# A change to a kernel

A Trainium2 kernel in raw Bass. Each change is traced through the code before it is run; then its result is given, and at the end why.

## The inputs

From the reference program:

~~~python
D_MODEL = 1024
BATCH = 1
SEQ = 1024
DEPTH = 1
DEC_BATCH = 8
DEC_SEQ = 1
PAST_LEN = 2048
PAGE_SIZE = 128
HEAD_DIM = 64
N_HEADS_SB = 8
SB_WIDTH = N_HEADS_SB * HEAD_DIM
SB_BLOCK = 128
SB_BIAS_INIT = -6.0
DIL_CONFIGS = ((128, 1), (512, 4), (2048, 16))
N_DIL_GROUPS = len(DIL_CONFIGS)
HEADS_PER_GROUP = 4
DIL_GROUP_WIDTH = HEADS_PER_GROUP * HEAD_DIM
DIL_WIDTH = N_DIL_GROUPS * DIL_GROUP_WIDTH
IN_SPLITS = (SB_WIDTH,) * 3 + (DIL_WIDTH,) * 3 + (D_MODEL,) * 2
IN_WIDTH = sum(IN_SPLITS)
ROPE_THETA = 10000.0
RMS_EPS = 1e-6
N_EXPERTS = 64
N_EXPERT_GROUPS = 8
TOPK_GROUPS = 4
TOP_K = 8
D_EXPERT = 256
D_SHARED = 256
ROUTED_SCALE = 2.5
MOE_BLOCK_PROMPT = 128
MOE_BLOCK_SAMPLE = 8
kernel_name = 'hybrid_stickbreak_dilated_moe_step'
F32 = jnp.float32
_drawn_inputs = setup_inputs
def setup_inputs(seed: int = 0) -> dict:
    key = jax.random.key(seed)
    ks = iter(jax.random.split(key, 32))
    def nrm(shape, scale=1.0):
        return jax.random.normal(next(ks), shape, jnp.float32) * scale
    def gain(shape):
        return 1.0 + nrm(shape, 0.02)
    n_pages = PAST_LEN // PAGE_SIZE
    n_used = DEC_BATCH * n_pages
    n_pool = n_used + max(1, n_used // 4)
    inp = {}
    inp['x_prompt'] = nrm((BATCH, SEQ, D_MODEL))
    inp['x_sample'] = nrm((DEC_BATCH, DEC_SEQ, D_MODEL))
    inp['cache_sb_kv'] = nrm((DEPTH, n_pool, PAGE_SIZE, 2, N_HEADS_SB, HEAD_DIM))
    inp['page_table'] = jax.random.permutation(next(ks), n_pool)[:n_used].reshape(DEC_BATCH, n_pages).astype(jnp.int32)
    for g, (win, _) in enumerate(DIL_CONFIGS):
        inp['cache_win%d_kv' % g] = nrm((DEPTH, DEC_BATCH, min(win, PAST_LEN), 2, HEADS_PER_GROUP, HEAD_DIM))
    inp['norm1_g'] = gain((DEPTH, D_MODEL))
    inp['w_in'] = nrm((DEPTH, D_MODEL, IN_WIDTH), D_MODEL ** -0.5)
    inp['qn_g'] = gain((DEPTH, HEAD_DIM))
    inp['kn_g'] = gain((DEPTH, HEAD_DIM))
    inp['sb_bias'] = SB_BIAS_INIT + nrm((DEPTH, N_HEADS_SB), 0.1)
    inp['w_br_a'] = nrm((DEPTH, SB_WIDTH, D_MODEL), SB_WIDTH ** -0.5)
    inp['w_br_b'] = nrm((DEPTH, DIL_GROUP_WIDTH, D_MODEL), DIL_GROUP_WIDTH ** -0.5)
    inp['w_out'] = nrm((DEPTH, D_MODEL, D_MODEL), D_MODEL ** -0.5)
    inp['norm2_g'] = gain((DEPTH, D_MODEL))
    inp['w_router'] = nrm((DEPTH, D_MODEL, N_EXPERTS), D_MODEL ** -0.5)
    inp['router_bias'] = nrm((DEPTH, N_EXPERTS), 0.01)
    inp['w_e_gate'] = nrm((DEPTH, N_EXPERTS, D_MODEL, D_EXPERT), D_MODEL ** -0.5)
    inp['w_e_up'] = nrm((DEPTH, N_EXPERTS, D_MODEL, D_EXPERT), D_MODEL ** -0.5)
    inp['w_e_down'] = nrm((DEPTH, N_EXPERTS, D_EXPERT, D_MODEL), D_EXPERT ** -0.5)
    inp['w_s_gate'] = nrm((DEPTH, D_MODEL, D_SHARED), D_MODEL ** -0.5)
    inp['w_s_up'] = nrm((DEPTH, D_MODEL, D_SHARED), D_MODEL ** -0.5)
    inp['w_s_down'] = nrm((DEPTH, D_SHARED, D_MODEL), D_SHARED ** -0.5)
    return inp
def setup_inputs(seed=0):
    import zlib
    import numpy as np
    out = dict(_drawn_inputs(seed))
    spreads = {}
    factors = {'qn_g': 3.554, 'kn_g': 3.178}
    for name, (base, spread) in spreads.items():
        noise = np.random.default_rng([zlib.crc32(name.encode()), seed]).standard_normal(out[name].shape)
        drawn = base * np.exp(spread * noise) if base else spread * noise
        out[name] = __import__('jax').numpy.asarray(drawn.astype(out[name].dtype))
    for name, factor in factors.items():
        out[name] = (out[name] * factor).astype(out[name].dtype)
    return out
~~~

## The kernel

This version passes the check below. Parts that the changes do not touch are left out, as marked.

~~~python
import math
from contextlib import ExitStack
import numpy as np
import concourse.bass as bass
from concourse import mybir
ALU = mybir.AluOpType
ACT = mybir.ActivationFunctionType
F32 = mybir.dt.float32
F32R = mybir.dt.float32r
I32 = mybir.dt.int32
AX_X = mybir.AxisListType.X
P = 128
D = 1024
S = 1024
NS = 8
T = S + NS
NT = S // P + 1
# ... lines 18 to 20 left out
HD = 64
SBH = 8
SBW = SBH * HD
WIN = (128, 512, 2048)
DIL = (1, 4, 16)
NG = 3
GH = 4
GW = GH * HD
DW = NG * GW
KC = D // P
E = 64
# ... lines 32 to 34 left out
TOPK = 8
DE = 256
BLK = 160
QT = 4
TURN = 2
NBLK = -(-((T * TOPK + E * (BLK - 1)) // BLK) // TURN) * TURN
# ... lines 41 to 46 stand in the diff
GATE_W0 = GATE_H0 + KC * S + SBW
def gate_loads(nc, a, sc):
    w_in = [nc.alloc_semaphore(name=f"g_w_in{i}") for i in range(GATE_RING)]
    h_in = [nc.alloc_semaphore(name=f"g_h_in{i}") for i in range(len(GATE_PIECES))]
    br_in = nc.alloc_semaphore(name="g_br_in")
# ... lines 52 to 66 left out
OUT_EARLY = 2
def out_piece(turned, c):
    flat = turned[:, :, :].rearrange("p a b -> p (a b)")
    at = GATE_W0 + (c + 1) * KC * P if c < OUT_EARLY else c * D
    return flat[:, at:at + D]
# ... lines 72 to 83 left out
def build(nc, a, o):
# ... lines 85 to 89 left out
    scratch = dict(
        ht=dram("ht_scratch", [P, KC * T]),
        samp=dram("samp_scratch", [NS, 3 * SBW + 3 * DW]),
        dv=dram("dv_scratch", [S, DW]),
# ... lines 94 to 97 left out
        x2=dram("x2_scratch", [T + BLK, D]),
        sz=dram("sz_scratch", [P, NS * NPAGES * SBH]),
        h2=dram("h2_scratch", [T + BLK, D]),
        table=dram("table_scratch", [(E * -(-T // BLK) + 1) * BLK, 2], I32),
    )
    with ExitStack() as ctx:
        sb = lambda name, shape, dt=F32: ctx.enter_context(nc.sbuf_tensor(name, shape, dt))
        held = []
        def semaphore(name):
            held.append(nc.alloc_semaphore(name=name))
            return held[-1]
        scratch["semaphore"] = semaphore
        scratch["gate"] = gate_loads(nc, a, scratch)
        ident = sb("ident", [P, P])
        expert_row = sb("expert_row", [1, NBLK + 1], I32)
        slot_info = sb("slot_info", [P, NBLK, 4], I32)
        with ExitStack() as attention:
            turned = attention.enter_context(nc.sbuf_tensor("turned", [P, 20, S], F32))
            phase_project(nc, a, o, scratch, ident, turned)
            branches = ctx.enter_context(ExitStack())
            odT = branches.enter_context(nc.sbuf_tensor("odT", [P, GW // P, T], F32))
            phase_windows(nc, a, o, scratch, ident, turned, odT)
            oT = branches.enter_context(nc.sbuf_tensor("oT", [P, SBH // 2, T], F32))
            phase_stick(nc, a, o, scratch, ident, turned, oT, odT)
            nc.clear_and_free_semaphores(held)
# ... lines 123 to 130 stand in the diff
    items = plan_projection()
    NI = len(items)
    NSTAGE = 4
    w_view = a["w_in"][0].rearrange("(p c) n -> p c n", c=KC)
# ... lines 135 to 141 left out
    CHUNK_AT.update({4 * NT + t: 3 * NT + n for n, t in enumerate((0, 2, 4, 6, 7))})
# ... lines 143 to 146 left out
    with ExitStack() as ctx:
        sb = lambda name, shape, dt=F32: ctx.enter_context(nc.sbuf_tensor(name, shape, dt))
        sem = sc["semaphore"]
# ... lines 150 to 158 left out
        pages = sb("pages", [1, NS * NPAGES], I32)
# ... lines 160 to 177 left out
        sin_gain = sb("sin_gain", [P, 2, NT, HD])
        pP = ctx.enter_context(nc.psum_tensor("pP", [P, 4, 512], F32))
        pH = ctx.enter_context(nc.psum_tensor("pH", [P, D], F32))
        pT = ctx.enter_context(nc.psum_tensor("pT", [P, 2, 512], F32))
# ... lines 182 to 235 left out
        def stores(i):
# ... lines 237 to 241 left out
            if n in (1, 2):
                dst = (sb_prompt[0, 0, r0:r0 + P, n - 1] if t < NT - 1 else sb_sample[0, :, 0, n - 1])
                out.append((dst.rearrange("s h d -> s (h d)"), 0, SBW))
            if n >= 3:
                for half in range(items[i]["w"] // GW):
                    part, g = divmod(2 * (n - 3) + half, NG)
# ... lines 248 to 260 left out
        with nc.Block() as block:
            @block.sync
            def _(sp):
                def load_x(t):
                    m = rows_of(t)
                    src = a["x_prompt"][0, t * P:t * P + P] if t < NT - 1 else a["x_sample"][:, 0]
                    sp.dma_start(xin[:m, t % 2, :], src).then_inc(x_in[t % 2], 16)
                def load_keys(n):
# ... lines 269 to 273 left out
                    for j in range(GP):
                        pg = sp.value_load(pages[0:1, n * GP + j:n * GP + j + 1], min_val=0, max_val=n_pool - 1)
                        sp.dma_start(kbuf[:, n % NKB, j, :], pool_kv[bass.ds(pg, 1), :, 0, :].rearrange("n p d -> (n p) d")).then_inc(k_in[n % NKB], 16)
# ... lines 277 to 279 left out
                sp.dma_start(ident[:, :], a["ident"]).then_inc(ident_in, 16)
# ... lines 281 to 294 left out
                for i in range(NI):
                    t = items[i]["t"]
                    if plan[i]:
# ... lines 298 to 302 left out
                        for dst, c0, w in plan[i]:
                            sp.dma_start(dst, stage[:m, i % NSTAGE, c0:c0 + w]).then_inc(stored[i % NSTAGE], 16)
# ... lines 305 to 340 left out
            def _(act):
# ... lines 342 to 346 left out
                def split_w(u):
# ... lines 348 to 354 left out
                    act.activation(w_hi(u), w_raw(u), ACT.Copy).then_inc(w_hi_ready, 1)
                def square(t):
# ... lines 357 to 360 left out
                    act.activation(rms[:m, t:t + 1], ss[:m, t:t + 1], ACT.Sqrt, scale=1.0 / D, bias=eps[:m, :]).then_inc(rms_ready, 1)
                def take_hT(t):
# ... lines 363 to 367 left out
                    act.activation(rawT(t), pH[:, :].rearrange("p (c t) -> p c t", t=P)[:, :, :m], ACT.Copy).then_inc(raw_ready, 1)
                    act.wait_ge(raw_ready, t + 1)
                    act.activation(hT_hi[:, :, t * P:t * P + m], rawT(t), ACT.Copy).then_inc(hi_ready, 1)
# ... lines 371 to 381 left out
                for i in range(NI + 3):
# ... lines 383 to 388 left out
                    if 0 <= j < NI and items[j]["normed"]:
                        m = rows_of(items[j]["t"])
                        act.wait_ge(sqr_used, n_normed[j + 1])
                        act.activation(hrms[:m, :], hss[:m, :], ACT.Sqrt, scale=1.0 / HD, bias=eps[:m, :]).then_inc(hrms_ready, 1)
# ... lines 393 to 399 left out
                    if i < NI:
# ... lines 401 to 409 left out
                        scale = HD ** -0.5 if items[i]["n"] == 0 else 1.0
                        act.activation(stage[:m, i % NSTAGE, :w], pP[:m, i % 4, :w], ACT.Copy, scale=scale).then_inc(stage_ready, 1)
                    j = i - 3
                    if j >= 0 and items[j]["turned"]:
# ... lines 414 to 419 left out
                        act.activation(turned[:, TURN_BASE[n]:TURN_BASE[n] + 4, t * P:(t + 1) * P],
                                       pT[:, n_turned[j] % 2, :].rearrange("p (c t) -> p c t", t=P),
                                       ACT.Copy).then_inc(turn_copied, 1)
# ... lines 423 to 425 left out
                def chain(ins):
                    steps[0] += 1
                    ins.then_inc(dve_step, 1)
                    dve.wait_ge(dve_step, steps[0])
# ... lines 430 to 570 left out
def phase_stick(nc, a, o, sc, ident, turned, oT, odT):
    QC = 512
    R = 2
# ... lines 574 to 602 left out
    def at(i, step):
# ... lines 604 to 607 left out
    with ExitStack() as ctx:
        sb = lambda name, shape, dt=F32: ctx.enter_context(nc.sbuf_tensor(name, shape, dt))
        sem = sc["semaphore"]
# ... lines 611 to 614 left out
        before = sb("before", [P, P])
# ... lines 616 to 636 left out
        top = sb("top_late", [P, NM, GH])
# ... lines 638 to 688 left out
        with nc.Block() as block:
# ... lines 690 to 820 left out
            def _(pool):
# ... lines 822 to 830 left out
                for i in range(TICKS):
                    if i < NI:
# ... lines 833 to 840 left out
                        dst, old, s_ = later[:, kk], later[:, 1 - kk], soft[:, i % R]
# ... lines 842 to 855 left out
                    if 0 <= i - PART < len(PARTS):
# ... lines 857 to 859 left out
                        if g < NG:
                            rows = comb[:, t, g, :GW].rearrange("p (h d) -> p h d", d=HD)
# ... lines 862 to 1020 left out
def phase_windows(nc, a, o, sc, ident, turned, odT):
# ... lines 1022 to 1026 left out
    for part in range(2):
# ... lines 1028 to 1034 left out
    PR = 8
# ... lines 1036 to 1055 left out
    with ExitStack() as ctx:
        sb = lambda name, shape, dt=F32: ctx.enter_context(nc.sbuf_tensor(name, shape, dt))
        sem = sc["semaphore"]
# ... lines 1059 to 1067 left out
        top = sb("top", [P, GH])
# ... lines 1069 to 1071 left out
        part = sb("part", [P, NG, GW])
# ... lines 1073 to 1090 left out
        pT = ctx.enter_context(nc.psum_tensor("pT_d", [P, GH * 2 * P], F32))
        pO = ctx.enter_context(nc.psum_tensor("pO_d", [P, 2, 512], F32))
        pM = ctx.enter_context(nc.psum_tensor("pM_d", [P, 512], F32))
# ... lines 1094 to 1138 left out
        with nc.Block() as block:
            @block.sync
            def _(sp):
# ... lines 1142 to 1144 left out
                for i in range(NI + 4):
                    if i < NI:
# ... lines 1147 to 1150 left out
                        for k in range(it["nk"]):
                            rows = token_rows(sc["dv"][:, g * GW:(g + 1) * GW], it, it["b"] - it["nk"] + 1 + k)
# ... lines 1153 to 1168 left out
                    if i == PACK[1] + 1:
                        sp.wait_ge(s_packed_ready, 1)
                        for g in range(NG):
                            sp.dma_start(sc["od"][g, S:T, :], s_packed[:, g, :]).then_inc(s_packed_out, 16)
# ... lines 1173 to 1176 left out
            def _(pe):
                def sample_values(groups):
                    for g in groups:
                        for h in range(GH):
                            for s in range(NS):
                                dst = pM[:NS, g % 2 * GW:(g % 2 + 1) * GW]
# ... lines 1183 to 1186 left out
                for i in range(-1, STEPS):
# ... lines 1188 to 1231 left out
                    if i == ZT - 1:
                        pe.wait_ge(z_ready, NU)
                        pe.transpose(pM[:NR, :P], z[:, :], ident[:, :]).then_inc(zt_psum, 1)
                    if i == ZM:
                        pe.wait_ge(se_ready, 1)
                        pe.transpose(pM[:, :NR], zt[:, :P], ident[:NR, :NR]).then_inc(e_psum, 1)
# ... lines 1238 to 1255 left out
            def _(act):
                for i in range(STEPS):
# ... lines 1258 to 1267 left out
                    if 0 <= j < NI:
# ... lines 1269 to 1272 left out
                        act.activation(eT[:, j % 2, :GH * nk * P], pT[:, :GH * nk * P], ACT.Copy).then_inc(eT_ready, 1)
                    j = i - 2
                    if 0 <= j < NI:
# ... lines 1276 to 1278 left out
                        act.activation(flat_o[:, j % 2, :], pO[:, j % 2, :GW], ACT.Copy).then_inc(flat_o_ready, 1)
# ... lines 1280 to 1286 left out
                    for t in tile_at(i, TURN_M):
                        m = rows_of(t)
                        act.wait_ge(mixed_psum, t + 1)
                        act.activation(odT[:, :, t * P:t * P + m], pM[:, :2 * P].rearrange("p (c t) -> p c t", c=2)[:, :, :m],
                                       ACT.Copy).then_inc(odT_ready, 1)
            @block.vector
            def _(dve):
                steps = [0]
                def chain(ins):
                    steps[0] += 1
                    ins.then_inc(step, 1)
                    dve.wait_ge(step, steps[0])
# ... lines 1299 to 1310 left out
                for i in range(STEPS):
                    if i < NI:
# ... lines 1313 to 1323 left out
                        for h in range(GH):
                            last = dve.tensor_tensor_reduce(e[:, i % ER, h, :nk * P], pS[:, h % 2, h // 2, :nk * P], mask, op0=ALU.add, op1=ALU.max,
                                                            scale=1.0, scalar=-BIG, accum_out=packed[:, i % PR, GW + h:GW + h + 1])
# ... lines 1327 to 1389 left out
            def _(pool):
# ... lines 1391 to 1397 left out
                def mix(t):
# ... lines 1399 to 1406 left out
                    pool.tensor_tensor(part[:m, 0, :], part[:m, 0, :], part[:m, 1, :], ALU.add).then_inc(part_step, 1)
# ... lines 1408 to 1410 left out
                    pool.tensor_tensor(mixed[:m, t % 2, :], part[:m, 0, :], part[:m, 2, :], ALU.add).then_inc(mixed_ready, 1)
                for s in range(NS):
# ... lines 1413 to 1415 left out
                    for g in range(NG):
                        rows = caches[g][0, s].rearrange("(p r) a h d -> p r (a h d)", r=DIL[g])[:, 0, :]
                        pool.dma_start(keys[:, s % NB, g * GW:(g + 1) * GW], rows[:, :GW]).then_inc(kq_in[s % NB], 16)
                for s in range(NS):
                    for g in range(NG):
                        rows = caches[g][0, s].rearrange("(p r) a h d -> p r (a h d)", r=DIL[g])[:, 0, :]
                        pool.dma_start(vals[:, s, g, :], rows[:, GW:]).then_inc(vals_in, 16)
# ... lines 1423 to 1429 left out
def phase_gate(nc, a, o, sc, turned, oT, odT):
# ... lines 1431 to 1438 left out
    with ExitStack() as ctx:
        sb = lambda name, shape, dt=F32: ctx.enter_context(nc.sbuf_tensor(name, shape, dt))
        sem = sc["semaphore"]
# ... lines 1442 to 1462 left out
        with nc.Block() as block:
# ... lines 1464 to 1500 left out
            def _(act):
                def split(m):
# ... lines 1503 to 1505 left out
                    act.activation(w_hi[:, m % RW], w_raw[:, m % RW], ACT.Copy).then_inc(w_hi_ready, 1)
                def split_h(piece):
                    n, c0, c1 = PIECES[piece]
                    act.wait_ge(h_in[piece], 16)
                    act.activation(hT_hi[:, c0:c1, n * NC:(n + 1) * NC], h_raw[:, n, c0:c1, :], ACT.Copy).then_inc(h_hi_ready, 1)
                def move_windows(s):
                    for g in range(NG):
                        src = caches[g][0, s].rearrange("w a h d -> (w a h d)")[2 * GW:]
                        dst = win_s[g][0, s].rearrange("w a h d -> (w a h d)")[:(WIN[g] - 1) * 2 * GW]
                        act.dma_start(dst.rearrange("(p n) -> p n", p=P), src.rearrange("(p n) -> p n", p=P)).then_inc(copies_out, 16)
# ... lines 1516 to 1568 left out
def expert_buffers(turned):
    flat = turned[:, :, :].rearrange("p a b -> p (a b)")
    w = flat[:, :6 * KC * DE].rearrange("p (r k n) -> p r k n", r=2, k=3)
    at = 2 * KC * T
    rows = [flat[:, at:at + D]]
    at += D + DE // P * D
    tail = [flat[:, at + r * (D // QT):at + (r + 1) * (D // QT)] for r in range(2)]
    at = KC * T + 4 * D + DE // P * T
    rows.append(flat[:, at:at + D])
    at = 6 * KC * DE
    y = flat[:, at:at + D]
    y_tail = flat[:, at + D:at + D + D // QT]
    return w, rows, tail, y, y_tail
# ... lines 1582 to 1588 stand in the diff
    CAP = -(-T // BLK)
    FILL = E * CAP // QT
    EXTRA = E * CAP
    NP = NT - 1
    QW = D // QT
    tile_of = lambda u: u - 1 if u else NT - 1
    first_row = lambda u: tile_of(u) * P
    rows_at = lambda u: rows_of(tile_of(u))
# ... lines 1597 to 1602 left out
    x2 = late[:, 2 * D:4 * D].rearrange("p (n d) -> p n d", d=D)
    at = 4 * D
    hid = late[:, at:at + NF * T].rearrange("p (f t) -> p f t", f=NF)
    at += NF * T
    silu = late[:, at:at + 2 * NC].rearrange("p (n t) -> p n t", n=2)
    up = late[:, at + 2 * NC:at + 4 * NC].rearrange("p (n t) -> p n t", n=2)
    at += 4 * NC
    table = late[:NBLK, at:at + 2 * BLK].bitcast(I32)
    tablef = late[:NBLK, at + 2 * BLK:at + 3 * BLK]
# ... lines 1612 to 1614 left out
    at = D + NF * D
    picked = spare[:, at:at + TOPK * E].rearrange("p (k e) -> p k e", e=E)
    tail_rows = spare[:NBLK, at + TOPK * E:at + TOPK * E + P]
# ... lines 1618 to 1621 left out
    with ExitStack() as ctx:
        sb = lambda name, shape, dt=F32: ctx.enter_context(nc.sbuf_tensor(name, shape, dt))
        sem = sc["semaphore"]
# ... lines 1625 to 1643 left out
        before = sb("before_r", [P, P])
# ... lines 1645 to 1647 left out
        tokid = sb("tokid", [P, NT], I32)
        turn_first = sb("turn_first", [P, NBLK // TURN])
        stride = sb("stride_row", [P, E])
        base = sb("base_row", [P, E])
# ... lines 1652 to 1667 left out
        dest = sb("dest", [P, NT * TOPK], I32)
        pairs = sb("token_weight", [P, NT * TOPK, 2], I32)
        pair_weight = pairs[:, :, 1].bitcast(F32)
        count = sb("count", [P, E])
        nblk = sb("nblk", [P, E])
        end = sb("end", [P, E])
        hit = sb("hit", [P, E])
        eb = sb("eb", [P, 6])
# ... lines 1676 to 1681 stand in the diff
        pR = ctx.enter_context(nc.psum_tensor("pR", [P, 512], F32))
        pP = ctx.enter_context(nc.psum_tensor("pP_r", [P, 512], F32))
        pC = pP[:, E:2 * E]
        w_in = sc["out_w_in"]
# ... lines 1686 to 1698 left out
        y_ready = sem("o_y_ready")
# ... lines 1700 to 1737 left out
        with nc.Block() as block:
            @block.sync
            def _(sp):
# ... lines 1741 to 1743 left out
                for dst, src in ((before[:, :], a["before"]), (ones[:, :], a["ones"]), (earlier[:, :, :], a["earlier"]),
                                 (number[:, :], a["number"]), (tokid[:, :], a["tokid"]), (turn_first[:, :], a["turn_first"]),
                                 (rbias[:, :], a["router_bias"].broadcast_to([P, E]))):
                    sp.dma_start(dst, src).then_inc(consts_in, 16)
# ... lines 1748 to 1750 left out
                sp.dma_start(sc["x2"][T:, :].rearrange("(p n) d -> p n d", n=5), zero.unsqueeze(1).broadcast_to([BLK // 5, 5, D])).then_inc(zero_out, 16)
                sp.wait_ge(fill_set, 1)
                sp.dma_start(by_block[:EXTRA, :].rearrange("(n b) x -> b n x", n=QT), fill.unsqueeze(1).broadcast_to([FILL, QT, 2 * BLK])).then_inc(fill_out, 16)
                sp.dma_start(by_block[EXTRA:EXTRA + 1, :], fill[0:1, :]).then_inc(fill_out, 16)
                for t in range(NT + 1):
                    if t < NT:
# ... lines 1757 to 1759 left out
                        src = a["x_prompt"][0, first_row(t):first_row(t) + P] if t else a["x_sample"][:, 0]
                        sp.dma_start(x[:m, t % 2, :], src).then_inc(x_in[t % 2], 16)
                    if t == 1:
                        for k, name in enumerate(("w_s_gate", "w_s_up")):
                            sp.dma_start(wgu[:, k, :, :], a[name][0].rearrange("(p c) f -> p c f", c=KC)).then_inc(ws_in, 16)
                        sp.wait_ge(y_ready, 2)
# ... lines 1766 to 1776 left out
                sp.wait_ge(y_ready, NT)
                for t in range(NT):
                    sp.dma_start(x1_row(t), sc["x1"][t * P:t * P + rows_of(t), :]).then_inc(xs_in, 16)
                for t in range(NT):
                    m = rows_of(t)
                    sp.wait_ge(x2_ready, t + 1)
                    sp.dma_start(sc["x2"][t * P:t * P + m, :], x2[:m, t % 2, :]).then_inc(x2_out[t % 2], 16)
# ... lines 1784 to 1786 left out
            def _(pool):
# ... lines 1788 to 1802 left out
                pool.indirect_dma_start(table, None, by_block, bass.IndirectOffsetOnAxis(ap=where[:NBLK, 0:1], axis=0)).then_inc(table_in, 16)
# ... lines 1804 to 1808 left out
                pool.indirect_dma_start(e_rows[0], None, sc["h2"], bass.IndirectOffsetOnAxis(ap=slot_info[:, 0, 0:1], axis=0)).then_inc(e_rows_in[0], 16)
                pool.indirect_dma_start(e_tail[0], None, sc["h2"].rearrange("t (q n) -> (t q) n", q=QT),
                                        bass.IndirectOffsetOnAxis(ap=slot_info[:, 0, 1:2], axis=0)).then_inc(e_rows_in[0], 16)
                pool.wait_ge(hid_ready, NGU)
                pool.nop(nofuse=True)
                pool.indirect_dma_start(e_rows[1], None, sc["h2"], bass.IndirectOffsetOnAxis(ap=slot_info[:, 1, 0:1], axis=0)).then_inc(e_rows_in[1], 16)
                pool.indirect_dma_start(e_tail[1], None, sc["h2"].rearrange("t (q n) -> (t q) n", q=QT),
                                        bass.IndirectOffsetOnAxis(ap=slot_info[:, 1, 1:2], axis=0)).then_inc(e_rows_in[1], 16)
            @block.tensor
            def _(pe):
                def out_chunk(t, c):
# ... lines 1820 to 1824 left out
                    if c == KC - 1:
                        last.then_inc(y_ready, 1)
                def decode_chunk(c):
# ... lines 1828 to 1830 left out
                    if c == KC - 1:
                        last.then_inc(y_ready, 1)
# ... lines 1833 to 1905 left out
                pe.matmul(pR[0:1, :NBLK], eb[:NBLK, 1:2], ident[:NBLK, :NBLK], start=True, stop=True).then_inc(eb_psum, 1)
# ... lines 1907 to 1911 left out
                pe.transpose(pT[:, 3 * P:3 * P + NBLK], tail_weight, ident[:NBLK, :NBLK]).then_inc(table_psum, 1)
# ... lines 1913 to 1924 left out
            def _(act):
                def high_mix(i):
                    if i >= 2:
                        act.wait_ge(y_ready, i)
                    act.activation(mix_hi[:, i % 2, :, :], mixT[:, :, i * P:i * P + P], ACT.Copy).then_inc(mhi_ready, 1)
                def gate(i):
# ... lines 1931 to 1934 left out
                    act.activation(up[:, i % 2, :], pG[:, i % 2, 1, :NC], ACT.Copy).then_inc(silu_ready, 1)
                high_mix(0)
                for c in range(KC):
                    act.wait_ge(w_in[c], 16)
                    act.activation(wo_hi[:, c, :], wo[c], ACT.Copy).then_inc(whi_ready, 1)
                high_mix(1)
                act.wait_ge(set_up, 2)
                for b in range(NT + 2):
                    if b < NT:
# ... lines 1944 to 1953 left out
                        act.activation(rms[:m, b:b + 1], ss[:m, b:b + 1], ACT.Sqrt, scale=1.0 / D, bias=eps[:m, :]).then_inc(rms_ready, 1)
# ... lines 1955 to 1957 left out
                    if 0 <= u < NT:
                        m = rows_at(u)
                        act.wait_ge(h2T_psum, u + 1)
                        act.activation(h2T[:, :, first_row(u):first_row(u) + m], pT[:, :].rearrange("p (c t) -> p c t", t=P)[:, :, :m], ACT.Copy).then_inc(h2T_ready, 1)
# ... lines 1962 to 1980 left out
            def _(dve):
                steps = [0]
                def chain(ins):
                    steps[0] += 1
                    ins.then_inc(step, 1)
                    dve.wait_ge(step, steps[0])
                bc = lambda ap, shape: ap.broadcast_to(shape)
                def low_mix(i):
                    dve.wait_ge(mhi_ready, i + 1)
                    if i >= 2:
                        dve.wait_ge(y_ready, i)
# ... lines 1992 to 2038 left out
                def count_blocks():
# ... lines 2040 to 2047 left out
                    dve.tensor_scalar(kept, past, float(E - 1), None, ALU.min).then_inc(eb_ready, 1)
# ... lines 2049 to 2055 left out
                    dve.tensor_scalar(where[:, :], row, float(EXTRA), None, ALU.add).then_inc(where_ready, 1)
                    chain(dve.tensor_scalar(turn_used[:, :], turn_first[:, :], end[:, E - 1:E], None, ALU.is_lt))
                    chain(dve.tensor_reduce(turns[:, :], turn_used[:, :], AX_X, ALU.add))
                    dve.tensor_scalar(expert_row[0:1, NBLK:], turns[0:1, :], -2.0, None, ALU.add).then_inc(row_ready, 1)
# ... lines 2060 to 2080 left out
                for b in range(NT + 4):
# ... lines 2082 to 2087 left out
                    if b < NT:
                        m = rows_at(b)
                        dve.wait_ge(y_ready, b + 1)
# ... lines 2091 to 2112 left out
                for q in range(QT):
                    dve.tensor_copy(tail_weight[:, q * (BLK - P):(q + 1) * (BLK - P)], slot_weight[:, P:])
                    last = dve.tensor_scalar(tail_rows[:, q * (BLK - P):(q + 1) * (BLK - P)], tablef[:, P:], float(QT), float(q), ALU.mult, ALU.add)
                last.then_inc(tablef_ready, 1)
                dve.wait_ge(eb_psum, 1)
                dve.tensor_copy(expert_row[0:1, :NBLK], pR[0:1, :NBLK]).then_inc(row_ready, 1)
                hidden(NGU - 1)
                dve.wait_ge(table_psum, 1)
                dve.tensor_copy(slot_info[:, :, 0], pT[:, :NBLK]).then_inc(slots_ready, 1)
                dve.tensor_copy(slot_info[:, :, 1], pT[:, P:P + NBLK]).then_inc(slots_ready, 1)
                dve.tensor_copy(slot_info[:, :, 2].bitcast(F32), pT[:, 2 * P:2 * P + NBLK]).then_inc(slots_ready, 1)
                dve.tensor_copy(slot_info[:, :, 3].bitcast(F32), pT[:, 3 * P:3 * P + NBLK]).then_inc(slots_ready, 1)
                for t in range(NT):
                    m = rows_of(t)
                    dve.wait_ge(shared_ready, t + 1)
                    if t == 0:
                        dve.wait_ge(xs_in, 16 * NT)
# ... lines 2130 to 2138 stand in the diff
    QW = D // QT
    JC = KC // QT
    LAG = 2
    FQ = DE // QT
    assert QT * TAIL == P
    h2_quarters = sc["h2"].rearrange("t (q n) -> (t q) n", q=QT)
    x2_quarters = sc["x2"].rearrange("t (q n) -> (t q) n", q=QT)
    w, rows, tail, y, y_tail = expert_buffers(turned)
    w_in, rows_in = sc["expert_in"]
    with ExitStack() as ctx:
        sb = lambda name, shape, dt=F32: ctx.enter_context(nc.sbuf_tensor(name, shape, dt))
        sem = sc["semaphore"]
        ghi = sb("w_gu_hi", [P, 2, 2, KC, DE], F32R)
        glo = sb("w_gu_lo", [P, 2, 2, KC, DE], F32R)
        whi = sb("w_e_hi", [P, 2, NF * D], F32R)
        wlo = sb("w_e_lo", [P, 2, NF * D], F32R)
# ... lines 2155 to 2160 stand in the diff
        silu = sb("silu_e", [P, DE])
        hid = sb("hid_e", [P, NF, P])
        silu_q = sb("silu_tail", [P, FQ])
        hid_q = sb("hid_tail_q", [P, FQ])
# ... lines 2165 to 2167 left out
        pX = ctx.enter_context(nc.psum_tensor("pX", [P, 2, 512], F32))
        pG = ctx.enter_context(nc.psum_tensor("pG_e", [P, 2, DE], F32))
        pW = ctx.enter_context(nc.psum_tensor("pW_e", [P, 512], F32))
        pH = ctx.enter_context(nc.psum_tensor("pH_e", [P, 512], F32))
        pY = ctx.enter_context(nc.psum_tensor("pY_e", [P, D], F32))
        pQ = ctx.enter_context(nc.psum_tensor("pQ_e", [P, 512], F32))
# ... lines 2174 to 2176 left out
        pick = ident[:, :].rearrange("p (f h t) -> p h f t", f=NF, h=2)
        y_out = sem("e_y_out")
        index_ready = sem("e_index_ready")
        target_ready = sem("e_target_ready")
# ... lines 2181 to 2194 left out
        hhi_ready = sem("e_hhi_ready")
        silu_q_ready = sem("e_silu_q_ready")
        hlo_ready = sem("e_hlo_ready")
        hid_t_ready = sem("e_hid_t_ready")
# ... lines 2199 to 2204 stand in the diff
            return not isinstance(it, int) or it * U + j >= back
        with nc.Block() as block:
            def load_last(eng):
                assert T * TOPK > 2 * U * BLK
                return eng.value_load(expert_row[0:1, NBLK:NBLK + 1], min_val=1, max_val=NBLK // U - 2) + 1
            @block.sync
            def _(sp):
                def expert(it, j):
                    return sp.value_load(expert_row[0:1, bass.ds(it * U + j, 1)], min_val=0, max_val=E - 1)
                def load(e, r, k):
                    sp.dma_start(w[:, r, k, :], expert_weights(a, k, e)).then_inc(w_in[k][r], 16)
                def load_gate_up(it, j):
                    e = expert(it, j)
                    if seen(it, j, 2):
                        sp.wait_ge(gut_ready, it * U + (j - 1))
                        sp.nop(nofuse=True)
# ... lines 2221 to 2224 left out
                def load_down(it, j):
                    e = expert(it, j)
                    if seen(it, j, 2):
                        sp.wait_ge(y_ready, it * U + (j - 1))
# ... lines 2229 to 2233 left out
                        if seen(it, j, 2):
                            load_down(it, j - 1)
                body(0)
                last = load_last(sp)
# ... lines 2238 to 2246 stand in the diff
                def gather(it, j):
                    r = j % 2
                    if seen(it, j, 2):
                        pool.wait_ge(x_psum, it * (3 * U) + 3 * (j - 1))
                    pool.tensor_copy(index[:, r, :], slot_info[:, bass.ds(it * U + j, 1), 0:2]).then_inc(index_ready, 1)
                    pool.wait_ge(index_ready, it * U + (j - 1))
                    pool.nop(nofuse=True)
                    pool.indirect_dma_start(rows[r], None, sc["h2"], bass.IndirectOffsetOnAxis(ap=index[:, r, 0:1], axis=0)).then_inc(rows_in[r], 16)
                    pool.indirect_dma_start(tail[r], None, h2_quarters, bass.IndirectOffsetOnAxis(ap=index[:, r, 1:2], axis=0)).then_inc(rows_in[r], 16)
                def aim(it, j):
                    pool.tensor_copy(target[:, j % 2, :], slot_info[:, bass.ds(it * U + j, 1), :]).then_inc(target_ready, 1)
                def scatter(it, j):
                    r = j % 2
                    pool.wait_ge(target_ready, it * U + (j + 1))
                    pool.wait_ge(y_copied, it * (2 * U) + 2 * (j + 1))
                    if seen(it, j, 1):
                        pool.wait_ge(y_out, it * (U * 32) + 32 * j)
                    pool.nop(nofuse=True)
                    pool.indirect_dma_start(sc["x2"], bass.IndirectOffsetOnAxis(ap=target[:, r, 0:1], axis=0), y, None,
# ... lines 2266 to 2271 stand in the diff
                            gather(it, j)
                        if old is not None:
                            aim(old, j)
                            scatter(old, j)
                for it in range(LAG):
                    body(it, None)
# ... lines 2278 to 2288 stand in the diff
                def turn_tail(it, j):
                    r = j % 2
                    pe.wait_ge(rows_in[r], it * (U * 16) + 32 * (j // 2 + 1))
                    if seen(it, j, 1):
# ... lines 2293 to 2295 left out
                    for c in range(JC):
                        last = pe.transpose(xT_turned[:, c, :], tail[r][:, c * P:(c + 1) * P], ident[:, :])
                    last.then_inc(x_psum, 1)
                def turn_rows(it, j):
# ... lines 2300 to 2302 left out
                    for q in range(2):
                        for c in range(4):
                            d0 = (4 * q + c) * P
                            last = pe.transpose(pX[:, q, c * P:(c + 1) * P], rows[r][:, d0:d0 + P], ident[:, :])
                        last.then_inc(x_psum, 1)
                def gate_up_tail(it, j):
# ... lines 2309 to 2314 left out
                    for c in range(KC):
                        for q in range(QT):
# ... lines 2317 to 2344 left out
                def down(it, j):
# ... lines 2346 to 2348 left out
                    if seen(it, j, 1):
                        pe.wait_ge(y_copied, it * (2 * U) + 2 * j)
# ... lines 2351 to 2357 left out
                def down_tail(it, j):
# ... lines 2359 to 2364 left out
                    last.then_inc(y_ready, 1)
# ... lines 2366 to 2389 left out
            def _(act):
                def gu_high(it, j, k):
# ... lines 2392 to 2395 left out
                    act.activation(ghi[:, r, k, :, :].rearrange("p c f -> p (c f)"), w[:, r, k, :], ACT.Copy).then_inc(ghi_ready, 1)
                def rows_high(it, j, q):
# ... lines 2398 to 2401 left out
                    act.activation(xhi[:, r, 4 * q:4 * q + 4, :], pX[:, q, :].rearrange("p (c t) -> p c t", t=P), ACT.Copy).then_inc(xhi_ready, 1)
                def w_high(it, j):
                    r = j % 2
                    act.wait_ge(w_in[2][r], it * (U * 8) + 16 * (j // 2 + 1))
                    if seen(it, j, 2):
                        act.wait_ge(y_ready, it * U + (j - 1))
                    act.activation(whi[:, r, :], w[:, r, 2, :], ACT.Copy).then_inc(whi_ready, 1)
# ... lines 2409 to 2418 left out
                def hid_high(it, j):
                    r = j % 2
                    act.wait_ge(hT_psum, it * U + (j + 1))
                    if seen(it, j, 2):
                        act.wait_ge(y_ready, it * U + (j - 1))
                    act.activation(hhi[:, r, :, :], hT, ACT.Copy).then_inc(hhi_ready, 1)
                def put(it, j):
                    act.wait_ge(y_ready, it * U + (j + 1))
                    act.wait_ge(target_ready, it * U + (j + 1))
                    if seen(it, j, 1):
# ... lines 2429 to 2434 stand in the diff
                        if which != "last" or j < U - 1:
                            rows_high(it, j + 1, 0)
                            rows_high(it, j + 1, 1)
                            gu_high(it, j + 1, 0)
# ... lines 2439 to 2443 left out
                        if which != "first" or j > 0:
                            put(it, j - 1)
                for k in range(2):
                    gu_high(0, 0, k)
                for q in range(2):
                    rows_high(0, 0, q)
                body(0, "first")
                last = load_last(act)
# ... lines 2452 to 2461 stand in the diff
                    r = j % 2
                    dve.wait_ge(ghi_ready, it * (2 * U) + (2 * j + k + 1))
                    if seen(it, j, 2):
                        dve.wait_ge(gu_ready, it * U + (j - 1))
# ... lines 2466 to 2474 left out
                def take_tail(it, j):
# ... lines 2476 to 2479 left out
                    dve.tensor_copy(xt[:, r, :, :].rearrange("p (q c) t -> p q c t", c=JC),
                                    xT_turned.rearrange("p c (q t) -> p q c t", q=QT)).then_inc(xt_ready, 1)
                def w_low(it, j):
                    r = j % 2
                    dve.wait_ge(whi_ready, it * U + (j + 1))
                    if seen(it, j, 2):
                        dve.wait_ge(y_ready, it * U + (j - 1))
# ... lines 2487 to 2498 left out
                def hid_low(it, j):
                    r = j % 2
                    dve.wait_ge(hhi_ready, it * U + (j + 1))
                    if seen(it, j, 2):
                        dve.wait_ge(y_ready, it * U + (j - 1))
# ... lines 2504 to 2575 left out
~~~

## The check

Each version is built for the chip and then run in the instruction-level simulator with its race detector on. The run must end, and the outputs must be finite and agree with the reference within bounds. A version can fail by a data race, a semaphore race, a deadlock, NaN or inf, wrong values, a read of memory that it has not written, or a refusal by the build. The simulator fills memory that was never written with NaN and refuses most reads of bytes that still belong to an earlier tile.

## Change 1, to the kernel above

~~~diff
--- before.py
+++ after.py
@@ -41,6 +41,7 @@
 SLOTS = NBLK * BLK
 EPS = 1e-6
 BIG = 1e30
+FAR = 1 << 16
 GATE_RING = 3
 GATE_PIECES = ((0, 0, KC // 2), (0, KC // 2, KC), (1, 0, KC), (2, 0, KC))
 GATE_H0 = KC * S + SBW
@@ -123,8 +124,9 @@
             nc.all_engine_barrier()
             phase_gate(nc, a, o, scratch, turned, oT, odT)
             branches.close()
-            phase_out_route(nc, a, o, scratch, ident, turned, expert_row, slot_info)
-            phase_experts(nc, a, o, scratch, ident, turned, expert_row, slot_info)
+            slot_decode = attention.enter_context(nc.sbuf_tensor("slot_decode", [P, NBLK, 2], I32))
+            phase_out_route(nc, a, o, scratch, ident, turned, expert_row, slot_info, slot_decode)
+            phase_experts(nc, a, o, scratch, ident, turned, expert_row, slot_info, slot_decode)
 def phase_project(nc, a, o, sc, ident, turned):
     (y_prompt, y_sample, sb_prompt, sb_sample, win0_p, win0_s, win1_p, win1_s, win2_p, win2_s) = o
     win_p, win_s = (win0_p, win1_p, win2_p), (win0_s, win1_s, win2_s)
@@ -1582,7 +1584,7 @@
 def expert_weights(a, k, e):
     name = ("w_e_gate", "w_e_up", "w_e_down")[k]
     return a[name][0].rearrange("e (p c) f -> e p (c f)", p=P)[bass.ds(e, 1)].rearrange("e p n -> (e p) n")
-def phase_out_route(nc, a, o, sc, ident, turned, expert_row, slot_info):
+def phase_out_route(nc, a, o, sc, ident, turned, expert_row, slot_info, slot_decode):
     NC = T // 3
     NF = DE // P
     NGU = 3 * NF
@@ -1676,6 +1678,7 @@
         turn_used = sb("turn_used", [P, NBLK // TURN])
         turns = sb("turns", [P, 1])
         where = sb("where", [P, 1], I32)
+        beyond = sb("beyond", [P, 2, NBLK])
         pY = ctx.enter_context(nc.psum_tensor("pY", [P, 2, D], F32))
         pG = pY[:, :, :].rearrange("p n (k c) -> p n k c", k=2)
         pT = ctx.enter_context(nc.psum_tensor("pT2", [P, D], F32))
@@ -2130,9 +2133,13 @@
                     if t >= 2:
                         dve.wait_ge(x2_out[t % 2], 16 * (t // 2))
                     dve.tensor_tensor(x2[:m, t % 2, :], pY[:m, t % 2, :], x1_row(t), ALU.add).then_inc(x2_ready, 1)
+                for n, rows in enumerate((S, QT * S)):
+                    index = pT[:, n * P:n * P + NBLK]
+                    chain(dve.tensor_scalar(beyond[:, n, :], index, float(rows), float(FAR), ALU.is_lt, ALU.mult))
+                    chain(dve.scalar_tensor_tensor(slot_decode[:, :, n], index, -float(rows), beyond[:, n, :], ALU.add, ALU.add))
                 dve.wait_ge(slots_ready, 4)
                 dve.wait_ge(row_ready, 2)
-def phase_experts(nc, a, o, sc, ident, turned, expert_row, slot_info):
+def phase_experts(nc, a, o, sc, ident, turned, expert_row, slot_info, slot_decode):
     U = TURN
     NF = DE // P
     TAIL = BLK - P
@@ -2155,6 +2162,8 @@
         index = sb("index", [P, 2, 2], I32)
         target = sb("target", [P, 2, 4], I32)
         scale = target[:, :, :].bitcast(F32)
+        target_decode = sb("target_decode", [P, 2, 2], I32)
+        y_end, tail_end = rows[0], tail[0]
         xhi = sb("xT_hi", [P, 2, KC, P], F32R)
         xlo = sb("xT_lo", [P, 2, KC, P], F32R)
         xt = sb("xT_tail", [P, 2, KC, TAIL])
@@ -2199,6 +2208,10 @@
         y_ready = sem("e_y_ready")
         y_copied = sem("e_y_copied")
         copied = sem("c_copied")
+        decode_ready = sem("c_decode_ready")
+        out_quarters = o[0][0].rearrange("t (q n) -> (t q) n", q=QT)
+        out_decode = o[1].rearrange("t n d -> (t n) d")
+        decode_quarters = o[1].rearrange("t n (q d) -> (t n q) d", q=QT)
         def half_rows(ap, h):
             return ap[h * (S // 2):(h + 1) * (S // 2), :].rearrange("(p n) d -> p (n d)", p=P)
         def seen(it, j, back):
@@ -2238,9 +2251,12 @@
                 with sp.Fori(1, last + 1) as it:
                     body(it)
                 load_down(last, U - 1)
-                sp.wait_ge(y_out, last * (U * 32) + U * 32)
+                sp.wait_ge(y_out, last * (U * 32))
                 sp.dma_start(o[1][:, 0], sc["x2"][S:T, :]).then_inc(copied, 16)
-                sp.dma_start(half_rows(o[0][0], 0), half_rows(sc["x2"], 0)).then_inc(copied, 16)
+                for h in range(2):
+                    sp.dma_start(half_rows(o[0][0], h), half_rows(sc["x2"], h)).then_inc(copied, 16)
+                sp.wait_ge(y_out, last * (U * 32) + U * 64)
+                sp.nop(nofuse=True)
                 sp.wait_ge(copied, 48)
             @block.gpsimd
             def _(pool):
@@ -2266,6 +2282,23 @@
                                             compute_op=ALU.add).then_inc(y_out, 16)
                     pool.indirect_dma_start(x2_quarters, bass.IndirectOffsetOnAxis(ap=target[:, r, 1:2], axis=0), y_tail, None,
                                             compute_op=ALU.add).then_inc(y_out, 16)
+                def scatter_last(it, j):
+                    src, src_tail = (y, y_tail) if j == 0 else (y_end, tail_end)
+                    aim(it, j)
+                    pool.tensor_copy(target_decode[:, j, :], slot_decode[:, bass.ds(it * U + j, 1), :]).then_inc(decode_ready, 1)
+                    pool.wait_ge(target_ready, it * U + (j + 1))
+                    pool.wait_ge(decode_ready, j + 1)
+                    pool.wait_ge(y_copied, it * (2 * U) + 2 * (j + 1))
+                    if j == 0:
+                        pool.wait_ge(copied, 48)
+                    else:
+                        pool.wait_ge(y_out, it * (U * 32) + 64 * j)
+                    pool.nop(nofuse=True)
+                    for dst, at, rows_at, part in ((o[0][0], target, S, src), (out_quarters, target, QT * S, src_tail),
+                                                   (out_decode, target_decode, NS, src), (decode_quarters, target_decode, QT * NS, src_tail)):
+                        k = 1 if part is src_tail else 0
+                        pool.indirect_dma_start(dst, bass.IndirectOffsetOnAxis(ap=at[:, j, k:k + 1], axis=0), part, None,
+                                                bounds_check=rows_at - 1, oob_is_err=False, compute_op=ALU.add).then_inc(y_out, 16)
                 def body(it, old):
                     for j in range(U):
                         if seen(it, j, 2):
@@ -2278,11 +2311,13 @@
                 last = load_last(pool)
                 with pool.Fori(LAG, last + 1) as it:
                     body(it, it - LAG)
-                for n in range(LAG):
+                for n in range(1, LAG):
                     for j in range(U):
-                        aim(last - (LAG - 1 - n), j)
-                        scatter(last - (LAG - 1 - n), j)
-                pool.wait_ge(y_out, last * (U * 32) + U * 32)
+                        aim(last - n, j)
+                        scatter(last - n, j)
+                for j in range(U):
+                    scatter_last(last, j)
+                pool.wait_ge(y_out, last * (U * 32) + U * 64)
                 pool.nop(nofuse=True)
             @block.tensor
             def _(pe):
@@ -2429,6 +2464,12 @@
                         act.wait_ge(y_out, it * (U * 32) + 32 * j)
                     act.activation(y, pY[:, :], ACT.Copy, scale=scale[:, j % 2, 2:3]).then_inc(y_copied, 1)
                     act.activation(y_tail, pQ[:, :QW], ACT.Copy, scale=scale[:, j % 2, 3:4]).then_inc(y_copied, 1)
+                def put_end(it):
+                    j = U - 1
+                    act.wait_ge(y_ready, it * U + (j + 1))
+                    act.wait_ge(target_ready, it * U + (j + 1))
+                    act.activation(y_end, pY[:, :], ACT.Copy, scale=scale[:, j % 2, 2:3]).then_inc(y_copied, 1)
+                    act.activation(tail_end, pQ[:, :QW], ACT.Copy, scale=scale[:, j % 2, 3:4]).then_inc(y_copied, 1)
                 def body(it, which):
                     for j in range(U):
                         gate_tail(it, j)
@@ -2452,10 +2493,7 @@
                 with act.Fori(1, last) as it:
                     body(it, "middle")
                 body(last, "last")
-                put(last, U - 1)
-                act.wait_ge(y_out, last * (U * 32) + U * 32)
-                act.dma_start(half_rows(o[0][0], 1), half_rows(sc["x2"], 1)).then_inc(copied, 16)
-                act.wait_ge(copied, 48)
+                put_end(last)
             @block.vector
             def _(dve):
                 def gu_low(it, j, k):
~~~

### Trace

1. The diff in order.
- `FAR = 1 << 16`.
- `slot_decode` [P, NBLK, 2] I32, placed after `branches.close()` and passed to both late phases.
- `beyond` [P, 2, NBLK] in the routing phase; at its end, DVE reads of `pT` and writes of `slot_decode`.
- In the expert phase: `target_decode`, aliases `y_end, tail_end = rows[0], tail[0]`, semaphore `decode_ready`, output views.
- sync: waits for `last*64`, makes three copies, then waits for `last*64+128` on `y_out`.
- gpsimd: `scatter_last`; the trailing loop becomes `range(1, LAG)`.
- ACT: `put_end` replaces the last `put`; its output copy and its waits go.

2. Sizes. NBLK: 1032*8 + 64*159 = 18432, over 160 is 115.2, so 116. `slot_decode` takes 928 bytes per partition. The printed expert-phase buffers are:
- `turned` 81920, `ident` 512, `expert_row` 468, `slot_info` 1856, `slot_decode` 928
- `ghi` and `glo` 65536, `whi` and `wlo` 32768
- `index`, `target` and `target_decode` 64
- `xhi` and `xlo` 16384, `xt` 2048, `silu` and `hid` 2048, the two quarter buffers 512

The sum is 205044. With `hhi` and `hlo` at their used shape (4096) it is 209140 against 212992, the Trainium skill's roughly 208 KiB usable (SBUF page). Three buffer lines are left out; 944 new bytes leave about 3.8 KB for what else they hold. No overflow follows from the printed lines. The total for the routing phase cannot be formed.

3. Does `slot_decode` land on live data? It is entered after `odT` and `oT` are released, above `turned`, and its stack unwinds before `turned`. The weights prefetched for the out phase are read as views of `turned` (`out_piece`), so they are not under it.

4. Index arithmetic. For n=0, `index = pT[:, 0:116]` holds token rows. Row 5: is_lt 1024 gives 1, times 65536; 5-1024+65536 = 64517. Row 1024 gives 0 and row 1031 gives 7. A filler row at or above T=1032 gives 8 or more. For n=1 the indices are 4*row+q: 4096 gives 0, 4127 gives 31, 4128 gives 32, and 0 gives 61440. Nothing is negative and fp32 holds all values exactly. The bounds 7 and 31 keep exactly the decode rows. On the prompt side 1023 and 4095 drop decode and filler rows.

5. Operands of those DVE instructions. `tensor_scalar` has one PSUM source. `scalar_tensor_tensor` has `pT` in PSUM and `beyond` in SBUF, hence one PSUM tensor, which the skill's PSUM page allows. Both start at partition 0. `chain` waits for `beyond` before it is read, and for `slot_decode` before the block ends. `pT` was already covered by `dve.wait_ge(table_psum, 1)`. Could the PE write `pT` again meanwhile? The last printed `pT` write is the one that increments `table_psum`; the following PE lines are left out, but the consumer after them reads `pY`, other banks.

6. Does pool see `slot_decode` in the next phase? It is written before the block ends, just as `slot_info` is, and `chain` holds DVE until the write has completed. The phase change is the same boundary that hands over `expert_row`.

7. Pool's order of blocks. Body runs for it=0,1, then 2..last with old = it-2, so scatters reach last-2. The loop `range(1, 2)` handles last-1, and `scatter_last` handles last, j=0 and 1. Every block is covered once. `y_out` at that point is 2*last blocks * 32 = last*64, which sync waits for before copying. No later increment exists until `copied` reaches 48, so that wait cannot be met by other increments.

8. Final counts. Sync issues one decode copy and two halves: 48. Pool j=0 waits for `copied` 48, issues four DMAs, +64. Pool j=1 waits for `last*64 + 64`, the full issued sum, then issues four more: `last*64 + 128`, equal to `U*64`. Both final waits match. The skill's DMA page warns that accumulating DMAs on the same bytes lose updates; between blocks these waits separate them, and the copies have landed before the first add.

9. Within one block, four adds are in flight. Can two hit one row? A block belongs to one expert, and a token picks an expert once; main slots and tail slots are different slots. Prompt and decode outputs are separate tensors. Filler indices are out of bounds and skipped. So bytes are disjoint, and the index sets are unique.

10. Is `y_end` free? `turned` offsets: `w` 0..12288, `y` 12288..13312, `y_tail` ..13568, `rows[1]` 14416..15440, `rows[0]` 16512..17536, `tail[0]` 19584..19840. The last gather into `rows[0]` is for (last, 0), whose `rows_in` the PE waits for before transposing. `put_end` waits for `y_ready` at last*2+2, after all PE work. No gather follows. Hence ACT's write has no open reader or writer.

11. Is `y` safe for j=0? `put(last, 0)` waits for `y_out` last*64 and pool reads `y` after `y_copied` last*4+2. The final block does not write `y`, so the slow adds of j=0 are undisturbed. `scatter_last` j=1 waits for last*4+4, the two increments of `put_end`.

12. Reuse of `target`. `aim(last, 0)` overwrites slot 0, last read by scatter (last-1, 0); scatter (last-1, 1) had waited for that one's `y_out`. `aim(last, 1)` comes after pool passed `copied` 48, itself after `y_out` last*64, which covers scatter (last-1, 1). ACT's scale reads precede the `y_copied` values waited for. `target_decode` has a slot per j, and `decode_ready` 1 and 2 match.

13. Could it be a cycle? `put_end` needs `aim(last, 1)`, which needs the `copied` wait, which needs sync, which needs `y_out` last*64 from scatter (last-1, 1). That needs `y_copied` from `put(last-1, 1)`, run in ACT's last body at j=0. `put(last, 0)` needs `aim(last, 0)`, issued before the `copied` wait. Sync's `load_down` needs only earlier `y_ready`. The chain ends.

14. Accumulating indirect DMA goes out on gpsimd, where the skill's DMA page puts accumulation. It does not say how a skipped out-of-bounds index behaves with accumulation; the arguments name the skip plainly, and whole-DMA increments are expected to remain 16.

15. Weighing: the riskiest new access is the accumulate into the outputs just after the plain copies. It is closed by `pool.wait_ge(copied, 48)` at j=0 and the `y_out` wait at j=1. Remaining doubt lies in left-out allocations and the builder's view of bounds-checked adds. The forecast is a pass.

Verdict before the run: it passes the check (chance of passing: 82 in 100).

### Result

The version passed the check. It also gave the right result on a Trainium2 chip.

## Why change 1 passed

A near version was refused by the build:

~~~text
AssertionError: ran out of SBUF while allocating tensor sin_gain (dt.float32[128, 2, 9, 64]); need 4608B, have 3936B (base=225408, top=229344)
  line 2610, in kernel: build(nc, a, o)
  line 118, in build: phase_project(nc, a, o, scratch, ident, turned)
  line 180, in phase_project: sin_gain = sb("sin_gain", [P, 2, NT, HD])
  line 150, in <lambda>: sb = lambda name, shape, dt=F32: ctx.enter_context(nc.sbuf_tensor(name, shape, dt))
~~~

From that version to this one:

~~~diff
--- before.py
+++ after.py
@@ -113,5 +113,4 @@
         expert_row = sb("expert_row", [1, NBLK + 1], I32)
         slot_info = sb("slot_info", [P, NBLK, 4], I32)
-        slot_decode = sb("slot_decode", [P, NBLK, 2], I32)
         with ExitStack() as attention:
             turned = attention.enter_context(nc.sbuf_tensor("turned", [P, 20, S], F32))
@@ -126,4 +125,5 @@
             phase_gate(nc, a, o, scratch, turned, oT, odT)
             branches.close()
+            slot_decode = attention.enter_context(nc.sbuf_tensor("slot_decode", [P, NBLK, 2], I32))
             phase_out_route(nc, a, o, scratch, ident, turned, expert_row, slot_info, slot_decode)
             phase_experts(nc, a, o, scratch, ident, turned, expert_row, slot_info, slot_decode)
@@ -2256,6 +2256,7 @@
                 for h in range(2):
                     sp.dma_start(half_rows(o[0][0], h), half_rows(sc["x2"], h)).then_inc(copied, 16)
+                sp.wait_ge(y_out, last * (U * 32) + U * 64)
+                sp.nop(nofuse=True)
                 sp.wait_ge(copied, 48)
-                sp.wait_ge(y_out, last * (U * 32) + U * 64)
             @block.gpsimd
             def _(pool):
@@ -2298,5 +2299,5 @@
                         k = 1 if part is src_tail else 0
                         pool.indirect_dma_start(dst, bass.IndirectOffsetOnAxis(ap=at[:, j, k:k + 1], axis=0), part, None,
-                                                bounds_check=rows_at - 1, compute_op=ALU.add).then_inc(y_out, 16)
+                                                bounds_check=rows_at - 1, oob_is_err=False, compute_op=ALU.add).then_inc(y_out, 16)
                 def body(it, old):
                     for j in range(U):
~~~

The rule comes from the message: a buffer must fit between `base` and `top` at its own allocation, beside everything then open. The tight place is not the late phases that use `slot_decode`, but `phase_project`, which never touches it.

`slot_decode` is [P, 116, 2] I32, so 116 * 2 * 4 = 928 bytes per partition. The near version opened it next to `slot_info`, before `turned`, so it was held through the projection. `sin_gain` needs 2 * 9 * 64 * 4 = 4608 bytes and found 229344 - 225408 = 3936, which is 672 short. Taking the 928 bytes away leaves 4864, enough with 256 to spare. The message names `sin_gain` in `phase_project`, which agrees.

In this version `attention.enter_context(nc.sbuf_tensor("slot_decode", ...))` stands after `branches.close()`. The projection buffers, `odT` and `oT` are released by then, `turned` is still open, and the first write comes later, in `phase_out_route`.

The ordering risk is an accumulate overtaking the plain copy into the outputs. `pool.wait_ge(copied, 48)` covers all three copies, and the second block waits for `last * 64 + 64`. A version without those waits was not run.

The trace in hindsight. The forecast was right. Steps 7 to 12 close the ordering risks, with `copied` at 48 and `y_out` at `last*64`, `+64` and `+128`. Step 3 quoted the placement after `oT` and `odT` are released, but only asked about live data. Step 2 summed the expert phase, 209140 bytes, and did not ask about `phase_project`, the tight phase.



Steps 2 and 5 leaned on left-out lines, as did the filler rows of step 4. Step 14 guessed how a skipped index counts. The pass settles that space sufficed in both late phases and, in the simulator and on the chip, that the bounds-checked accumulates gave the right result.

To carry over. When a change adds a buffer to an outer allocation scope, check the fullest phase during which it stays open, even one that never uses it, and not only the phases that read or write it.
